# A change to a kernel

A Trainium2 kernel in raw Bass. Each change is traced through the code before it is run; then its result is given, and at the end why.

## The inputs

From the reference program:

~~~python
D_MODEL = 1024
BATCH = 1
SEQ = 512
DEPTH = 2
A_GROUPS = 8
A_GROUP_DIM = 64
A_WIDTH = A_GROUPS * A_GROUP_DIM
A_CHUNK = 128
B_HEADS = 8
B_HEAD_DIM = 64
B_WIDTH = B_HEADS * B_HEAD_DIM
B_BRANCHES = ((128, 1), (512, 4), (2048, 16))
B_BLOCK = 128
C_HEADS = 4
C_DK = 128
C_DV = 256
C_GATE_RANK = 16
C_TAU = 16.0
C_CHUNK = 64
D_FF = 2816
CONV_W = 3
EPS = 1e-6
NEG = -1e30
N_EVEN = (DEPTH + 1) // 2
N_ODD = DEPTH // 2
EVEN_IN = 2 * A_WIDTH + 3 * B_WIDTH
ODD_IN = 2 * C_HEADS * C_DK + 2 * C_HEADS * C_DV + C_GATE_RANK
N_HEADS_ATTN = 8
HEAD_DIM = 64
N_KV_GROUPS = 2
HEADS_PER_GROUP = N_HEADS_ATTN // N_KV_GROUPS
D_ATTN = N_HEADS_ATTN * HEAD_DIM
D_KV = N_KV_GROUPS * HEAD_DIM
D_CONV = D_MODEL - D_ATTN
CONV_WIDTH = 3
CMP_BLOCK = 32
CMP_STRIDE = 16
CMP_OVERLAP = CMP_BLOCK // CMP_STRIDE
CMP_HIDDEN = 256
SEL_BLOCK = 64
SEL_RATIO = SEL_BLOCK // CMP_STRIDE
N_SELECT = 16
WINDOW = 512
Q_BLOCK = 128
ROPE_THETA = 500000.0
ROPE_DIM = HEAD_DIM // 4
NEG_INF = -1e30
def setup_inputs(seed=0):
    out = dict(first_inputs(seed))
    for name, value in second_inputs(seed + 1).items():
        if name != "x":
            out[name + "_2"] = value
    return out
def setup_inputs(seed=0):
    import zlib
    import numpy as np
    out = dict(_drawn_inputs(seed))
    spreads = {}
    factors = {'ev_a_ln_b': 8.0,
     'ev_q_g': 5.195,
     'ev_k_g': 4.489,
     'ffn_conv_b': 4.357,
     'cmp_pe_k_2': 8.0,
     'cmp_pe_v_2': 2.941,
     'ffn2_norm_post_2': 2.714}
    for name, (base, spread) in spreads.items():
        noise = np.random.default_rng([zlib.crc32(name.encode()), seed]).standard_normal(out[name].shape)
        drawn = base * np.exp(spread * noise) if base else spread * noise
        out[name] = __import__('jax').numpy.asarray(drawn.astype(out[name].dtype))
    for name, factor in factors.items():
        out[name] = (out[name] * factor).astype(out[name].dtype)
    return out
~~~

## The kernel

This version passes the check below. Parts that the changes do not touch are left out, as marked.

~~~python
from contextlib import ExitStack
import numpy as np
import concourse.bass as bass
from concourse import mybir
F32 = mybir.dt.float32
F32R = mybir.dt.float32r
I32 = mybir.dt.int32
ALU = mybir.AluOpType
ACT = mybir.ActivationFunctionType
AX = mybir.AxisListType
P = 128
T = 512
D = 1024
KT = D // P
FF = 2816
# ... lines 16 to 19 left out
CW = 256
HD = 64
CHUNK = KT * CW
RING = 4
# ... lines 24 to 27 left out
TT = T // P
N_NORMS = 10
N_POST = 6
PC = {}
def _columns():
    at = 0
# ... lines 34 to 41 left out
EVEN_IN = 10
ODD_IN = 13
B_IN = 16
# ... lines 45 to 50 stand in the diff
        self.n, self.per, self.i = {}, {}, None
        self.chunk = self.group = self.flip = 0
    def slot(self, ahead=0):
        return (self.group + self.flip + ahead) % 2
    def __call__(self, sem, k=1):
# ... lines 56 to 58 left out
    def skip(self, sem, k=1):
        self.n[id(sem)] = self.n.get(id(sem), 0) + k
    def loop(self, eng, trips, body):
        before, marks = dict(self.n), (self.chunk, self.group)
        body(Nowhere(), 0)
        per = {k: v - before.get(k, 0) for k, v in self.n.items() if v != before.get(k, 0)}
        moved = (self.chunk - marks[0], self.group - marks[1])
        self.n, (self.chunk, self.group) = dict(before), marks
        with eng.Fori(0, trips, 1) as i:
            self.per, self.i = per, i
            body(eng, i)
        self.per, self.i = {}, None
        self.n = {**before, **{k: before.get(k, 0) + trips * v for k, v in per.items()}}
        self.chunk, self.group = marks[0] + trips * moved[0], marks[1] + trips * moved[1]
# ... lines 73 to 84 left out
class Core:
    def __init__(self, nc, ctx):
        self.nc = nc
        def at(name, shape, offset, dt=F32, parts=P):
            t = nc.alloc_sbuf_tensor_at(name, [parts, *shape], dt, offset=offset)
            n = -(-int(np.prod(shape)) * 4 // 32) * 32
            return t, offset + n
# ... lines 92 to 97 left out
        MH = o
        self.hid_hi, o = at("hid_hi", [FT, T], MH, F32R)
        ML = o
        self.hid_lo, o = at("hid_lo", [FT, T], ML, F32R)
        RAW = o
        self.stage, o = at("stage", [RING, CHUNK], RAW)
        self.w_lo, _ = at("w_lo", [RING, KT, CW], RAW, F32R)
        self.w_hi, o = at("w_hi", [RING, KT, CW], o, F32R)
        self.rstd, o = at("rstd", [T], o)
        self.acc, o = at("acc", [2, T], o)
# ... lines 108 to 111 left out
        self.diag, _ = at("diag", [TT, P], o)
        self.gate, o = at("gate", [2, T + 2], o)
        self.par, o = at("par", [PCOLS], o)
        self.ident, o = at("ident", [P], o)
# ... lines 116 to 122 left out
        self.y, _ = at("y", [KT, T], HH)
        M1, M2 = MH + 8 * T * 4, ML + 8 * T * 4
        self.ev_qk, _ = at("ev_qk", [8, T], M1)
        self.ev_u, _ = at("ev_u", [4, T], M1 + 16384)
        self.ev_mask, _ = at("ev_mask", [T], M1 + 24576)
        self.tri, _ = at("tri", [P], M1 + 26624)
        self.ev_vx, _ = at("ev_vx", [TT, 512], M2)
        self.ev_bs, _ = at("ev_bs", [4, P], M2 + 8192)
        self.ev_vtok, _ = at("ev_vtok", [TT, 512], M2 + 16384)
        self.ev_ws, _ = at("ev_ws", [8, P], M2 + 24576)
        self.ev_mix, _ = at("ev_mix", [4, T], ML + 8192)
        self.ev_p = [at(f"ev_p{i}", [2, T], o)[0] for i, o in enumerate((M2, M2 + 4096, M2 + 10240))]
        self.ev_pT, _ = at("ev_pT", [2, 2, T], HL)
        self.od_q, _ = at("od_q", [4, T], M1)
        self.od_k, _ = at("od_k", [4, T], M1 + 8192)
        self.od_b, _ = at("od_b", [T], M1 + 16384)
        self.od_e1, _ = at("od_e1", [T], M1 + 18432)
        self.od_e2, _ = at("od_e2", [T], M1 + 20480)
        self.od_e3, _ = at("od_e3", [T], M1 + 22528)
        self.od_s0, _ = at("od_s0", [4, CW], M1 + 24576)
        self.od_vtok, _ = at("od_vtok", [TT, 1024], M2)
        self.od_at, _ = at("od_at", [TT, P], M2 + 18432)
        self.od_ga, _ = at("od_ga", [T], M2 + 20480)
        self.od_reset, _ = at("od_reset", [T], M2 + 22528)
        self.od_wa, _ = at("od_wa", [512], M2 + 24576)
        self.od_mask, _ = at("od_mask", [P], M2 + 26624, I32)
        self.od_decays, _ = at("od_decays", [4, 8], M2 + 27648)
        self.od_kstoks, _ = at("od_kstoks", [4, T], ML + 8192)
        self.od_s1, _ = at("od_s1", [3, CW], MH + 12288)
        self.od_t1, _ = at("od_t1", [T], ML)
        self.od_t2, _ = at("od_t2", [T], ML + 2048)
# ... lines 154 to 160 stand in the diff
        self.b_amask, _ = at("b_amask", [T], MH + 4160)
        self.b_den, _ = at("b_den", [4, 4], M1 + 24064)
        self.b_nmax, _ = at("b_nmax", [4, 4], M1 + 24128)
        self.b_cst, _ = at("b_cst", [2, 16], M1 + 24192)
# ... lines 165 to 172 stand in the diff
        self.b_w2k, _ = at("b_w2k", [2, P], M2 + 24576)
        self.b_w2v, _ = at("b_w2v", [2, HD], M2 + 25600)
        self.b_hT, _ = at("b_hT", [2, 2, 4, 32], M2 + 26112)
        self.b_kc, _ = at("b_kc", [32], M2 + 28160)
        self.b_va, _ = at("b_va", [2, TT, 2, HD], MH)
        self.b_cos, _ = at("b_cos", [T], MH + 4160)
        self.b_g, _ = at("b_g", [TT, 24], MH + 6208)
        self.b_identr, _ = at("b_identr", [P], MH + 7104, F32R)
        self.b_valid, _ = at("b_valid", [1], MH + 7616)
        self.b_sin, _ = at("b_sin", [T], MH + 8192)
        self.b_ang, _ = at("b_ang", [T], MH + 10240)
        self.b_pos, _ = at("b_pos", [T], MH + 12288, I32)
# ... lines 185 to 191 stand in the diff
        self.m = [self.mp[i // 2][:, i % 2, :] for i in range(4)]
        self.score_slot = {}
        self.result_slot = {}
        def sem(name):
            return ctx.enter_context(nc.semaphore(name))
# ... lines 197 to 210 left out
        self.w_lo_done = sem("w_lo_done")
        self.chunk_done = sem("chunk_done")
        self.group_taken = sem("group_taken")
# ... lines 214 to 235 left out
        self.tok_ready = sem("tok_ready")
        self.tok_copied = sem("tok_copied")
# ... lines 238 to 277 left out
        self.b_masks_loaded = sem("b_masks_loaded")
        self.w2_loaded = sem("w2_loaded")
        self.angle_ready = sem("angle_ready")
        self.trig_ready = sem("trig_ready")
        self.kc_taken = sem("kc_taken")
        self.pairs_loaded = sem("pairs_loaded")
# ... lines 284 to 291 stand in the diff
        self.cmp_hT = sem("cmp_hT")
        self.cmp_out = sem("cmp_out")
        self.cmp_copied = sem("cmp_copied")
# ... lines 295 to 319 left out
        self.a_gate_exp = sem("a_gate_exp")
# ... lines 321 to 338 left out
        self.w_loaded = [ctx.enter_context(nc.semaphore(f"w_loaded{i}")) for i in range(RING)]
# ... lines 340 to 344 left out
def chunk_products(pe, n, c, acc, hi, lo, nk, k0=0, start=True, stop=True, wait_k=None, mt=2, at={}):
    s = n.chunk % RING
    if n.chunk > 1:
        pe.wait_ge(c.w_lo_done, n(c.w_lo_done))
    for k in range(nk):
# ... lines 350 to 355 left out
        if wait_k is not None:
# ... lines 357 to 363 left out
    last.then_inc(c.chunk_done, 1)
    n.chunk += 1
def token_products(pe, n, c, acc, at={}):
# ... lines 367 to 383 left out
def group_slot(pe, n, c):
    if n.group >= 2:
        pe.wait_ge(c.group_taken, n(c.group_taken))
    n.group += 1
    return c.ps[n.slot(-1)]
# ... lines 389 to 400 left out
        last = pe.matmul(bank[:, i:i + 1], src[:, i * P:(i + 1) * P], ones[:, 0:1],
                         start=start and i == 0, stop=stop and i == TT - 1)
# ... lines 403 to 409 left out
        last = pe.transpose(bank[:, i * P:(i + 1) * P], cols[:, i:i + 1].to_broadcast([P, P]), c.ident[:, :])
# ... lines 411 to 416 left out
def first_pair(pe, n, c, accs):
    slots = [n.chunk % RING, (n.chunk + 1) % RING]
    pe.wait_ge(c.w_lo_done, n(c.w_lo_done, 2))
    for k in range(KT):
# ... lines 421 to 429 left out
        for j in range(2):
# ... lines 431 to 433 left out
            if k == KT - 1:
                last.then_inc(c.chunk_done, 1)
    n.chunk += 2
def first_chunk(pe, n, c, acc):
    s = n.chunk % RING
    pe.wait_ge(c.w_lo_done, n(c.w_lo_done))
# ... lines 440 to 449 left out
    last.then_inc(c.chunk_done, 1)
    n.chunk += 1
def chunk_halves(pe, n, c, acc, hi, lo, nk, k0, start, mid):
    s = n.chunk % RING
    pe.wait_ge(c.w_lo_done, n(c.w_lo_done))
    for m in range(2):
# ... lines 456 to 463 left out
        last.then_inc((c.bank0_done, c.chunk_done)[m], 1)
    n.chunk += 1
def keep_busy(pe, c, k):
    for _ in range(k):
# ... lines 468 to 479 left out
    chunk_products(pe, n, c, slot_after_extra(pe, n, c), c.h_hi, c.h_lo, KT, at={1: lambda: spread(pe, n, c)})
    chunk_products(pe, n, c, slot_after_extra(pe, n, c), c.h_hi, c.h_lo, KT)
    def pair(e, i):
        for _ in range(2):
# ... lines 484 to 489 left out
        acc = group_slot(pe, n, c)
# ... lines 491 to 499 left out
def out_tensor(pe, n, c):
    def two_groups(e, i):
        for _ in range(2):
            chunk_products(e, n, c, group_slot(e, n, c), c.hid_hi, c.hid_lo, KT)
    chunk_products(pe, n, c, group_slot(pe, n, c), c.hid_hi, c.hid_lo, KT, wait_k=c.hid_lo_done)
    chunk_products(pe, n, c, group_slot(pe, n, c), c.hid_hi, c.hid_lo, KT)
    chunk_products(pe, n, c, group_slot(pe, n, c), c.hid_hi, c.hid_lo, KT)
    chunk_products(pe, n, c, group_slot(pe, n, c), c.hid_hi, c.hid_lo, KT)
def split_next(act, n, c):
    s = n.chunk % RING
# ... lines 510 to 515 stand in the diff
    act.activation(c.col[:, 0:4], c.m[0][:, 0:4], ACT.Sqrt, bias=c.eps, scale=1.0 / D).then_inc(c.std_ready, 1)
def norm_copy(act, n, c):
    n.skip(c.acc_ready, 2)
    norm_std(act, n, c)
    act.wait_ge(c.spread_ready, n(c.spread_ready))
    act.activation(c.rstd[:, :], c.m[1][:, :], ACT.Copy).then_inc(c.rstd_copied, 1)
def next_h_scalar(act, n, c, m, ready, norm):
    if ready is not None:
        act.wait_ge(ready, n(ready))
    for j in range(2):
        col = PC["norm"] + norm * 8
        act.activation(tile(c.h_hi, 2 * m + j), tile(c.x, 2 * m + j), ACT.Copy,
                       scale=c.par[:, bass.ds(col + 2 * m + j, 1)]).then_inc(c.h_hi_done, 1)
# ... lines 529 to 531 left out
def ffn_in_scalar(act, n, c, conv):
    def pair(e, i, last=False):
        e.wait_ge(c.gate_ready, n(c.gate_ready))
        if conv is not None:
            for j in range(2):
                f = 2 * i + j
                col = PC["fcw"] + conv * FT * 3
                e.activation(c.sq[:, j, :], c.gate[:, j, 0:T], ACT.Identity,
                             bias=c.par[:, bass.ds(PC["fcb"] + conv * FT + f, 1)],
                             scale=c.par[:, bass.ds(col + f, 1)]).then_inc(c.conv_tap, 1)
# ... lines 542 to 549 left out
        e.activation(two(c.hid_hi, i), c.val[:, :, :], ACT.Copy).then_inc(c.hid_hi_done, 1)
# ... lines 551 to 557 left out
def result_scalar(act, n, c, chunks, norm, post):
# ... lines 559 to 564 left out
    for m in range(4):
        for _ in range(chunks):
            split_next(act, n, c)
        acc = c.ps[(c.result_slot[post] + m) % 2]
        if m < 3:
            act.wait_ge(c.chunk_done, n.chunk - AHEAD)
# ... lines 571 to 576 left out
        else:
# ... lines 578 to 581 left out
            act.wait_ge(c.chunk_done, n.chunk - AHEAD)
# ... lines 583 to 688 left out
        acc = c.ps[n.slot()]
# ... lines 690 to 756 left out
    def z(**kw):
        chunk_products(pe, n, c, group_slot(pe, n, c), c.h_hi, c.h_lo, KT, **kw)
    def zv(at={}):
# ... lines 760 to 828 left out
    z(at={4: lambda: sum_squares(pe, n, c), 6: lambda: spread(pe, n, c)})
    z(at={3: head_norm})
    z(at={3: head_norm, 5: row_sums})
    zv(at={3: head_norm})
    zv(at={3: head_norm})
# ... lines 834 to 846 left out
def even_scalar(act, n, c, norm, a, out):
# ... lines 848 to 879 left out
    def gelu(j):
        act.wait_ge(c.group_taken, n(c.group_taken))
        u = c.ev_u[:, 2 * j:2 * j + 2, :]
        act.activation(u, u, ACT.Gelu).then_inc(c.gelu_ready, 1)
# ... lines 884 to 938 left out
def even_vector(dve, n, c, norm):
    rstd = over_tiles(c.rstd[:, :])
    def take(dst):
        dve.wait_ge(c.chunk_done, n(c.chunk_done))
        dve.tensor_tensor(dst, c.ps[n.slot()][:, :, :], rstd, ALU.mult).then_inc(c.group_taken, 1)
        n.group += 1
        n.skip(c.group_taken)
# ... lines 946 to 1072 left out
def odd_tensor(pe, n, c, norm):
# ... lines 1074 to 1086 left out
    def kv(h, js):
# ... lines 1088 to 1130 left out
    def z(**kw):
        chunk_products(pe, n, c, group_slot(pe, n, c), c.h_hi, c.h_lo, KT, **kw)
    def zv(at={}):
# ... lines 1134 to 1136 left out
    z(at={**norm_hooks(pe, n, c), 7: lambda: logits(0)})
    z()
    z(at={4: lambda: turn(0), 5: lambda: logits(1)})
# ... lines 1140 to 1142 left out
    z(at={5: lambda: turn_out(0)})
    zv({0: lambda: turn(3), 2: lambda: attn(1), 5: lambda: late_kv(1), 7: lambda: output(1)})
    z(at={5: lambda: turn_out(1)})
    zv({2: lambda: attn(2), 5: lambda: late_kv(2), 7: lambda: output(2)})
    z(at={3: lambda: turn_out(2), 5: lambda: attn(3), 7: lambda: late_kv(3)})
    z(at={1: lambda: output(3), 6: lambda: turn_out(3)})
    out_tensor(pe, n, c)
def odd_scalar(act, n, c, norm, a, out):
# ... lines 1151 to 1178 left out
    def features(h):
        act.wait_ge(c.o_turned, n(c.o_turned))
        for k in range(2):
            last = act.activation(head_out(c, h)[:, k, :], c.m[1 + k][:, :], ACT.Copy,
                                  scale=c.par[:, PC["hg"] + k:PC["hg"] + k + 1])
# ... lines 1184 to 1237 left out
def odd_vector(dve, n, c, norm):
    def take(dst, part=P, mt=2):
        dve.wait_ge(c.chunk_done, n(c.chunk_done))
        dve.tensor_tensor(dst, c.ps[n.slot()][0:part, 0:mt, :], over_tiles(c.rstd[0:part, :], mt), ALU.mult)\
            .then_inc(c.group_taken, 1)
        n.group += 1
        dve.wait_ge(c.group_taken, n(c.group_taken))
# ... lines 1245 to 1312 left out
    def low(h):
        o = head_out(c, h)
        dve.wait_ge(c.hid_hi_done, n(c.hid_hi_done))
        for k in range(2):
            dve.tensor_tensor(c.hid_lo[:, 2 * h + k, :], o[:, k, :], c.hid_hi[:, 2 * h + k, :].bitcast(F32),
                              ALU.subtract).then_inc(c.hid_lo_done, 1)
# ... lines 1319 to 1364 left out
N_CMP = 31
BOTH = 2 * N_CMP
# ... lines 1367 to 1384 left out
    i, _, brs = STEPS[s]
    w = (i + 1) * P
    return c.b_p[:, s % 3, hh, r * w:(r + 1) * w]
# ... lines 1388 to 1413 stand in the diff
        if kv == 0:
            for k in range(2):
                last = pe.matmul(c.m[3][:, 0:BOTH], c.b_w2k[:, k, :], c.b_hT[:, k, :, 0, 0:N_CMP],
                                 start=k == 0, stop=k == 1)
        else:
            for g in range(2):
                for k in range(2):
                    last = pe.matmul(c.m[3][:, g * HD:(g + 1) * HD], c.b_hT[:, k, g, :, :], c.b_w2v[:, k, :],
                                     start=k == 0, stop=k == 1)
        last.then_inc(c.cmp_out, 1)
    def turn_k():
# ... lines 1425 to 1438 stand in the diff
    def gates_turn():
        pe.wait_ge(c.gates_taken, n(c.gates_taken))
        for t in range(TT):
            last = pe.transpose(c.m[1][:, t * 24:(t + 1) * 24], c.acc[0:24, 0, t * P:(t + 1) * P],
                                c.ident[0:24, 0:24])
        last.then_inc(c.gates_turned, 1)
    def scores(s):
        i, m, brs = STEPS[s]
        w = (i + 1) * P
        bank = score_view(c, l, s)
        if s < 3:
            pe.wait_ge(c.group_taken, n.group - (s < 2))
# ... lines 1451 to 1467 left out
    def values(s):
        i, m, brs = STEPS[s]
        pe.wait_ge(c.a_copied, 50 * l + 2 * s + 4)
        for r, br in enumerate(brs):
            for j in range(i + 1):
                t = r * (i + 1) + j
                for hh in range(2):
                    last = pe.matmul(c.m[2 + i % 2][HD * hh:HD * hh + HD, m * P:(m + 1) * P],
                                     c.b_va[:, br, j, hh, :], c.b_pT[:, s % 2, hh, t * P:(t + 1) * P],
                                     start=False, stop=group_ends(s) and r == len(brs) - 1 and j == i)
# ... lines 1478 to 1484 stand in the diff
                for hh in range(2):
                    rows = slice(HD * hh, HD * hh + HD)
# ... lines 1487 to 1517 left out
    first_pair(pe, n, c, [group_slot(pe, n, c), extra_slot(n, c)])
# ... lines 1519 to 1546 stand in the diff
    compressed_prob_turn()
    z()
    c.score_slot[l] = n.slot(1)
    z(at={4: lambda: scores(0), 6: lambda: scores(1)})
# ... lines 1551 to 1563 left out
    def half(acc, s, k0, start, stop, at={}):
# ... lines 1565 to 1583 left out
    pe.wait_ge(c.w_lo_done, n(c.w_lo_done))
    pe.wait_ge(c.hid_lo_done, n(c.hid_lo_done, 4))
    half(accs[0], slots[0], 4, True, False, at={7: o_sums})
    pe.wait_ge(c.w_lo_done, n(c.w_lo_done))
    half(accs[1], slots[1], 4, True, False, at={6: o_spread})
    first = n(c.hid_lo_done, 4) - 4
    tile_done = {k: (lambda k=k: pe.wait_ge(c.hid_lo_done, first + k + 1)) for k in range(4)}
    for j in range(2):
        half(accs[j], slots[j], 0, False, True, at=tile_done if j == 0 else {}).then_inc(c.chunk_done, 1)
# ... lines 1593 to 1596 left out
def nsa_scalar(act, n, c, l, norm, post, a, out):
# ... lines 1598 to 1602 left out
    act.dma_start(c.b_turn[:, :], a["b_turn"]).then_inc(c.turn_loaded, 16)
# ... lines 1604 to 1680 stand in the diff
    act.activation(c.b_p[:, 2, :, :], c.b_p[:, 2, :, :], ACT.Exp).then_inc(c.a_cmp_exp, 1)
    split_next(act, n, c)
    for hh in range(2):
        act.wait_ge(c.a_probT, 50 * l + hh + 1)
        act.activation(c.b_pcT[:, hh, :], c.m[hh][:, :], ACT.Copy).then_inc(c.a_copied, 1)
# ... lines 1686 to 1688 left out
    for s in range(N_STEPS + 4):
        if s >= 4 and group_ends(s - 4):
            i = STEPS[s - 4][0]
            bank = c.m[2 + i % 2][:, :].rearrange("p (m q) -> p m q", m=4)
# ... lines 1693 to 1696 left out
            act.activation(c.sq[:, 0, :].rearrange("p (m q) -> p m q", m=4), bank, ACT.Square).then_inc(c.a_oT, 1)
            groups += 1
        if 2 <= s < N_STEPS + 2:
            i, m, brs = STEPS[s - 2]
            w = (i + 1) * P * len(brs)
            for hh in range(2):
                act.wait_ge(c.a_probT, 50 * l + 2 * s - 2 + hh + 1)
                act.activation(c.b_pT[:, (s - 2) % 2, hh, 0:w], c.m[hh][:, 0:w], ACT.Copy).then_inc(c.a_copied, 1)
# ... lines 1705 to 1732 left out
    act.activation(c.col[:, 0:4], c.m[0][:, 0:4], ACT.Sqrt, bias=c.eps, scale=1.0 / 512).then_inc(c.half_std, 1)
# ... lines 1734 to 1740 stand in the diff
        dve.wait_ge(c.chunk_done, n(c.chunk_done))
        dve.scalar_tensor_tensor(dst, (c.mp[1] if extra else c.ps[n.slot()])[:, :, :], scale, over_tiles(c.rstd[:, :]),
                                 ALU.mult, ALU.mult).then_inc(c.group_taken, 1)
        n.group += 1
        n.flip += extra
        dve.wait_ge(c.group_taken, n(c.group_taken))
    def signal(sem):
        dve.memset(c.stat[:, 8:9], 0.0).then_inc(sem, 1)
# ... lines 1749 to 1751 left out
    def angle(t, quarter):
# ... lines 1753 to 1760 left out
        dve.tensor_scalar(t[:, :], t[:, :], -3.1415925, None, ALU.max).then_inc(c.angle_ready, 1)
    def rope_k(b):
# ... lines 1763 to 1765 left out
        dve.tensor_tensor(c.b_ang[:, :], c.m[1][:, :], c.b_sin[:, :], ALU.mult).then_inc(c.rope_read, 1)
        dve.wait_ge(c.rope_read, n(c.rope_read))
        step(dve.tensor_tensor(k, k, c.b_ang[:, :], ALU.add))
# ... lines 1769 to 1775 stand in the diff
        dve.wait_ge(c.rope_read, n(c.rope_read))
        dve.wait_ge(c.nsa_step, n(c.nsa_step))
        q = c.b_qr[:, 2 * j:2 * j + 2, :]
# ... lines 1779 to 1785 stand in the diff
                e = c.par[:, PC["pe"] + 32 * l + 16 * kv + 8 * half:][:, 0:8]
# ... lines 1787 to 1801 stand in the diff
        for m in (2 * j, 2 * j + 1):
            w = [c.par[:, PC["cw"] + 12 * l + 4 * k + m:][:, 0:1] for k in range(3)]
            step(dve.tensor_scalar(c.b_y[:, m, :], u[:, m % 2, :], w[2], None, ALU.mult))
# ... lines 1805 to 1817 stand in the diff
    norm_recip(dve, n, c)
    take(c.sq[:, :, :])
    signal(c.kc_taken)
# ... lines 1821 to 1823 left out
    dve.memset(c.b_kc[:, N_CMP:32], 0.0).then_inc(c.zeros_ready, 1)
# ... lines 1825 to 1828 left out
    angle(c.b_cos, 0.25)
# ... lines 1830 to 1848 stand in the diff
    n.group += 1
# ... lines 1850 to 1864 stand in the diff
    cst = c.b_cst[:, :, :].rearrange("p b r -> p (b r)")
# ... lines 1866 to 1900 left out
    for s in range(N_STEPS + 5):
# ... lines 1902 to 1905 left out
        if s < N_STEPS:
# ... lines 1907 to 1909 left out
            if s == 0:
                dve.wait_ge(c.b_masks_loaded, 48 * (l + 1))
# ... lines 1912 to 1946 left out
    for m in range(TT + 1):
# ... lines 1948 to 1951 left out
        if m >= 1:
            dve.wait_ge(c.a_val, 4 * l + m)
            dve.wait_ge(c.hid_hi_done, n(c.hid_hi_done))
            dve.tensor_tensor(c.hid_lo[:, m - 1, :], c.b_oT[:, m - 1, :], c.hid_hi[:, m - 1, :].bitcast(F32),
                              ALU.subtract).then_inc(c.hid_lo_done, 1)
    result_vector(dve, n, c, 1, norm, post)
def build(nc, a, out, plan, n_chunks):
    ctx = ExitStack()
    with ctx:
        c = Core(nc, ctx)
        block = ctx.enter_context(nc.Block())
        def each_chunk(eng, n, body):
            for s in range(RING):
                body(eng, s, s, True)
            rounds = n_chunks // RING
            n.loop(eng, rounds - 1, lambda e, i: [body(e, RING * (i + 1) + s, s, False) for s in range(RING)])
            for s in range(n_chunks % RING):
                body(eng, rounds * RING + s, s, False)
        @block.sync
        def _(sp):
# ... lines 1972 to 1983 left out
            def load(e, chunk, s, first):
                if first and s < 2:
                    return
                if not first:
                    e.wait_ge(c.chunk_done, n(c.chunk_done))
# ... lines 1989 to 1994 stand in the diff
            def low_part(e, chunk, s, first):
                if first and s == 0:
                    for p in range(PARTS):
                        e.wait_ge(c.part_hi, p + 1)
                        e.tensor_tensor(c.w_lo[:, 0, p, :], c.stage[:, 0, p * PART:(p + 1) * PART],
                                        c.w_hi[:, 0, p, :].bitcast(F32), ALU.subtract).then_inc(c.part_lo, 1)
                    return
                if first and s == 1:
                    for p in range(HALF):
                        e.wait_ge(c.part_hi, PARTS + p + 1)
                        k = slice(2 * p, 2 * p + 2)
                        e.tensor_tensor(c.w_lo[:, 1, k, :].rearrange("p k n -> p (k n)"),
                                        c.stage[:, 1, 2 * p * PART:2 * (p + 1) * PART],
                                        c.w_hi[:, 1, k, :].rearrange("p k n -> p (k n)").bitcast(F32),
                                        ALU.subtract).then_inc(c.part_lo, 1)
                    return
                e.wait_ge(c.w_hi_done, n(c.w_hi_done))
                for k in range(0, KT, 2):
                    last = e.tensor_tensor(c.w_lo[:, s, k:k + 2, :].rearrange("p k n -> p (k n)"),
                                           c.stage[:, s, k * CW:(k + 2) * CW],
# ... lines 2015 to 2021 stand in the diff
            for kind, kw in plan:
                TENSOR[kind](pe, n, c, **kw)
        @block.scalar
        def _(act):
# ... lines 2026 to 2028 left out
            act.dma_start(c.ident[:, :], a["ident"]).then_inc(c.ident_loaded, 16)
# ... lines 2030 to 2038 left out
def first_scalar(act, n, c, norm, a, out):
# ... lines 2040 to 2042 left out
    for k in range(PARTS):
# ... lines 2044 to 2047 left out
        act.activation(c.w_hi[:, 0, k, :], c.stage[:, 0, k * PART:(k + 1) * PART], ACT.Copy).then_inc(c.part_hi, 1)
    for p in range(HALF):
        if p % 2 == 0:
            act.wait_ge(c.w1_part[p // 2], 16)
        act.activation(c.w_hi[:, 1, 2 * p:2 * p + 2, :].rearrange("p k n -> p (k n)"),
                       c.stage[:, 1, 2 * p * PART:2 * (p + 1) * PART], ACT.Copy).then_inc(c.part_hi, 1)
# ... lines 2054 to 2059 left out
def first_vector(dve, n, c, norm):
    for k in range(KT):
        col = PC["norm"] + norm * 8 + k
        dve.wait_ge(c.h_hi_done, n(c.h_hi_done))
        dve.scalar_tensor_tensor(c.h_lo[:, k, :], c.x[:, k, :], c.par[:, col:col + 1],
                                 c.h_hi[:, k, :].bitcast(F32), ALU.mult, ALU.subtract).then_inc(c.h_lo_done, 1)
# ... lines 2066 to 2100 left out
        after = 4 + 3 * (l + 1) if l == 0 else None
# ... lines 2102 to 2105 left out
def weight_chunks(w):
    rows, cols = w.shape
    out = np.zeros((cols // CW, P, KT, CW), np.float32)
    k = rows // P
    out[:, :, :k] = w.reshape(k, P, cols // CW, CW).transpose(2, 1, 0, 3)
    return out.reshape(-1, P, CHUNK)
def padded(w):
    return np.concatenate([w, np.zeros((w.shape[0], CW - w.shape[1]), np.float32)], axis=1)
def ffn_chunks(gate, up, down):
    g, u = weight_chunks(gate), weight_chunks(up)
    both = np.stack([g, u], axis=1).reshape(-1, P, CHUNK)
    parts = [weight_chunks(down[D * j:min(D * (j + 1), FF)]) for j in range(3)]
    return [both, np.stack(parts, axis=1).reshape(-1, P, CHUNK)]
def all_chunks(a):
# ... lines 2120 to 2128 left out
    for l in range(2):
# ... lines 2130 to 2133 left out
        g = np.concatenate([g[..., 0].reshape(D, 8), g[..., 1:].transpose(0, 2, 1, 3).reshape(D, 16)], axis=1)
        bg, cg, xc = w[:, 1304:1816], w[:, 1816:2328], w[:, 2328:]
# ... lines 2136 to 2146 stand in the diff
    par = np.zeros((P, PCOLS), np.float32)
    def put(name, off, v):
# ... lines 2149 to 2171 left out
def constants():
# ... lines 2173 to 2189 left out
    return dict(
        ident=np.eye(P, dtype=np.float32), ones=np.ones((P, P), np.float32),
# ... lines 2192 to 2195 left out
        b_valid=(q >= 31).astype(np.float32), b_turn=turn)
# ... lines 2197 to 2221 left out
~~~

## The check

Each version is built for the chip and then run in the instruction-level simulator with its race detector on. The run must end, and the outputs must be finite and agree with the reference within bounds. A version can fail by a data race, a semaphore race, a deadlock, NaN or inf, wrong values, a read of memory that it has not written, or a refusal by the build. The simulator fills memory that was never written with NaN and refuses most reads of bytes that still belong to an earlier tile. The race detector takes semaphore waits and drains, with what follows from them, as order. Queue order serves between TensorE's matmuls and transposes, except in the row-tile case below; on another engine it does not order a compute instruction's write after an earlier compute instruction's read, whatever the distance. It also counts as data races, when nothing orders them, two engines on one PSUM bank and 32-partition quadrant, reads included; two matmuls from different row tiles of one tiling mode into one bank and quadrant; and two Pool instructions in which different Q7 cores both read or both write the same 16 partitions, the cores being counted from each operand's start partition. A wait on an engine's compute instruction covers its earlier compute instructions. Most reads of SBUF or PSUM bytes last written under another tensor's name are refused, padding included.

## Change 1, to the kernel above

~~~diff
--- before.py
+++ after.py
@@ -45,6 +45,9 @@
 OUT = 4
 FFN_IN = 2 * FPAIRS
 FFN_DOWN = 12
+FFN = FFN_IN + FFN_DOWN
+RAW_CHUNKS = [EVEN_IN + ODD_IN + 2 * OUT + 3 * FFN + l * (B_IN + OUT + 2 * FFN) + i for l in range(2)
+              for i in (5, 6, 10, 11)]
 N_CHUNKS = EVEN_IN + OUT + ODD_IN + OUT + 2 * (B_IN + OUT) + 6 * (FFN_IN + FFN_DOWN)
 class Count:
     def __init__(self):
@@ -154,7 +157,6 @@
         self.od_r, _ = at("od_r", [8, T], MH)
         self.b_q, _ = at("b_q", [4, T], M1)
         self.b_qr, _ = at("b_qr", [4, T], M1 + 8192)
-        self.b_flat, _ = at("b_flat", [1024], M1 + 12288)
         self.b_u = [at("b_u0", [2, T], M1 + 20480)[0], at("b_u1", [2, T], ML + 8192)[0]]
         self.b_vbd, _ = at("b_vbd", [2, 4, HD], M1 + 16384)
         self.b_pcT, _ = at("b_pcT", [2, T], M1 + 18432)
@@ -165,8 +167,7 @@
         self.b_k, _ = at("b_k", [2, T], M1 + 24576)
         self.b_cmask0, _ = at("b_cmask0", [TT, 4, 32], M1 + 24576)
         self.b_r, _ = at("b_r", [2, 2, T], M2)
-        self.b_a_hi, _ = at("b_a_hi", [2, 16 * 64], M2 + 8192, F32R)
-        self.b_a_lo, _ = at("b_a_lo", [2, 16 * 64], M2 + 16384, F32R)
+        self.b_a, _ = at("b_a", [2, 16 * 64], M2 + 8192)
         self.b_p, _ = at("b_p", [3, 2, T], M2)
         self.b_pT, _ = at("b_pT", [2, 2, T], M2 + 12288)
         self.b_oT, _ = at("b_oT", [4, T], M2 + 20480)
@@ -185,7 +186,7 @@
         self.b_turn, _ = at("b_turn", [P], MH + 14336)
         self.b_y, _ = at("b_y", [4, T], ML)
         self.b_kv, _ = at("b_kv", [2, T], ML + 8192)
-        self.b_h = [at("b_h0", [CW], ML + 12288)[0], at("b_h1", [CW], ML + 15360)[0]]
+        self.b_h, _ = at("b_h", [CW], ML + 12288)
         self.b_cmask, _ = at("b_cmask", [TT, 4, 32], ML + 13312, F32R)
         self.ps = [nc.alloc_psum_tensor(f"main{i}", [P, 2, T], F32) for i in range(2)]
         self.mp = [nc.alloc_psum_tensor(f"misc{i}", [P, 2, T], F32) for i in range(2)]
@@ -284,8 +285,6 @@
         self.gates_turned = sem("gates_turned")
         self.gates_taken = sem("gates_taken")
         self.a_ready = sem("a_ready")
-        self.a_hi_done = sem("a_hi_done")
-        self.a_lo_done = sem("a_lo_done")
         self.cmp_taken = sem("cmp_taken")
         self.cmp_gelu = sem("cmp_gelu")
         self.cmp_turned = sem("cmp_turned")
@@ -510,6 +509,10 @@
     act.wait_ge(c.w_loaded[s], n(c.w_loaded[s], 16))
     act.activation(c.w_hi[:, s, :, :].rearrange("p k n -> p (k n)"), c.stage[:, s, :], ACT.Copy)\
         .then_inc(c.w_hi_done, 1)
+    n.chunk += 1
+def leave_raw(n, c):
+    assert n.chunk in RAW_CHUNKS
+    n.skip(c.w_loaded[n.chunk % RING], 16)
     n.chunk += 1
 def norm_std(act, n, c):
     act.wait_ge(c.ssq_ready, n(c.ssq_ready))
@@ -1388,26 +1391,25 @@
 def nsa_tensor(pe, n, c, l, norm, post):
     def z(**kw):
         chunk_products(pe, n, c, group_slot(pe, n, c), c.h_hi, c.h_lo, KT, **kw)
-    def compressed(kv):
-        acc = group_slot(pe, n, c)
-        pe.wait_ge(c.a_lo_done, n(c.a_lo_done))
-        for half in range(2):
-            s = n.chunk % RING
-            pe.wait_ge(c.w_lo_done, n(c.w_lo_done))
-            for k in range(KT):
-                j = KT * half + k
-                x = [t[:, kv, j * BOTH:(j + 1) * BOTH] for t in (c.b_a_hi, c.b_a_lo)]
-                w = [t[:, s, k, :] for t in (c.w_hi, c.w_lo)]
-                for q, (a, b) in enumerate(((1, 0), (0, 1), (0, 0))):
-                    last = pe.matmul(acc[0:BOTH, 0, 0:CW], x[a], w[b], start=j == 0 and q == 0,
-                                     stop=j == 15 and q == 2)
-            last.then_inc(c.chunk_done, 1)
-            n.chunk += 1
-    def compressed_turn(kv):
+    def compressed(half):
+        if half == 0:
+            pe.wait_ge(c.a_ready, n(c.a_ready, 4))
+        for chunk in (n.chunk, n.chunk + 1):
+            assert chunk in RAW_CHUNKS
+            s = chunk % RING
+            pe.wait_ge(c.w_loaded[s], 16 * (chunk // RING + (s >= 2)))
+        for k in range(KT):
+            j = KT * half + k
+            for kv in range(2):
+                last = pe.matmul(c.m[2][HD * kv:HD * kv + HD, 0:CW], c.b_a[:, kv, j * BOTH:j * BOTH + HD],
+                                 c.stage[:, (n.chunk + kv) % RING, k * CW:(k + 1) * CW], start=j == 0,
+                                 stop=j == 15)
+        last.then_inc(c.chunk_done, 2)
+        n.chunk += 2
+    def compressed_turn():
         pe.wait_ge(c.cmp_gelu, n(c.cmp_gelu))
         for k in range(2):
-            last = pe.transpose(c.m[3][:, k * BOTH:(k + 1) * BOTH], c.b_h[kv][0:BOTH, k * P:(k + 1) * P],
-                                c.ident[0:BOTH, 0:BOTH])
+            last = pe.transpose(c.m[3][:, k * P:(k + 1) * P], c.b_h[:, k * P:(k + 1) * P], c.ident[:, :])
         last.then_inc(c.cmp_turned, 1)
     def compressed_out(kv):
         pe.wait_ge(c.cmp_hT, n(c.cmp_hT))
@@ -1425,14 +1427,14 @@
         pe.wait_ge(c.kv_taken, n(c.kv_taken))
         pe.matmul(c.m[1][:, :], c.b_turn[:, :], c.b_kv[:, 0, :], start=True, stop=True)\
             .then_inc(c.rope_ps, 1)
-    def turn_v():
+    def turn_v(bank):
         for t in range(TT):
-            last = pe.transpose(c.m[3][:, t * P:(t + 1) * P], c.b_kv[:, 1, t * P:(t + 1) * P], c.ident[:, :])
+            last = pe.transpose(bank[:, t * P:(t + 1) * P], c.b_kv[:, 1, t * P:(t + 1) * P], c.ident[:, :])
         last.then_inc(c.tok_ready, 1)
     def turn_q(j):
         pe.wait_ge(c.q_taken, n(c.q_taken))
         for k in range(2):
-            last = pe.matmul(c.m[1 - j + k][:, :], c.b_turn[:, :], c.b_q[:, 2 * j + k, :], start=True, stop=True)
+            last = pe.matmul(c.m[k][:, :], c.b_turn[:, :], c.b_q[:, 2 * j + k, :], start=True, stop=True)
         last.then_inc(c.rope_ps, 1)
     def rope_was_read():
         pe.wait_ge(c.rope_read, n(c.rope_read))
@@ -1478,7 +1480,7 @@
         if group_ends(s):
             last.then_inc(c.a_pv, 1)
     def compressed_scores():
-        pe.wait_ge(c.cmp_copied, 2 * l + 1)
+        pe.wait_ge(c.cmp_copied, 2 * l + 2)
         pe.wait_ge(c.masks_turned, 2 * (l + 1))
         for i in range(TT):
             for m in range(4):
@@ -1519,28 +1521,18 @@
     chunk_products(pe, n, c, slot_after_extra(pe, n, c), c.h_hi, c.h_lo, KT, at={1: lambda: spread(pe, n, c)})
     chunk_products(pe, n, c, slot_after_extra(pe, n, c), c.h_hi, c.h_lo, KT)
     pe.wait_ge(c.turn_loaded, 16 * (l + 1))
-    z(at={2: lambda: (turn_k(), turn_v())})
+    z(at={2: lambda: (turn_k(), turn_v(c.m[3]))})
     compressed(0)
     z()
-    rope_was_read()
-    turn_q(0)
-    pe.wait_ge(c.tok_copied, n(c.tok_copied))
-    compressed_turn(0)
+    z(mt=1, at={3: lambda: (rope_was_read(), turn_q(0))})
+    z(at={3: lambda: (rope_was_read(), turn_k(), turn_v(c.m[0])), 7: lambda: (rope_was_read(), gates_turn())})
     compressed(1)
-    compressed_out(0)
-    z(mt=1)
-    pe.wait_ge(c.cmp_copied, n(c.cmp_copied))
-    compressed_turn(1)
-    def values_out():
-        pe.wait_ge(c.cmp_copied, n(c.cmp_copied))
-        turn_v()
-    z(at={1: lambda: (rope_was_read(), turn_k()), 3: lambda: compressed_out(1), 6: values_out})
-    rope_was_read()
-    gates_turn()
-    z()
+    def turn_hidden():
+        pe.wait_ge(c.tok_copied, n(c.tok_copied, 2))
+        compressed_turn()
+    z(at={3: turn_hidden, 5: lambda: compressed_out(0), 7: lambda: compressed_out(1)})
     pe.wait_ge(c.a_gate_exp, l + 1)
     turn_q(1)
-    pe.wait_ge(c.tok_copied, n(c.tok_copied))
     compressed_scores()
     z()
     rope_was_read()
@@ -1604,77 +1596,71 @@
     act.wait_ge(c.spread_ready, n(c.spread_ready))
     act.activation(c.rstd[:, :], c.m[1][:, :], ACT.Copy).then_inc(c.rstd_copied, 1)
     split_next(act, n, c)
-    act.dma_start(c.b_cmask0[:, :, :, :], a["b_cmask"]).then_inc(c.b_masks_loaded, 16)
-    act.dma_start(c.b_valid[:, :], a["b_valid"]).then_inc(c.b_masks_loaded, 16)
-    act.dma_start(c.b_w2k[:, :, :], a["w2k"][l]).then_inc(c.w2_loaded, 16)
-    act.dma_start(c.b_w2v[:, :, :], a["w2v"][l]).then_inc(c.w2_loaded, 16)
     act.wait_ge(c.kc_taken, n(c.kc_taken))
     for par in range(2):
         for g in range(2):
             act.dma_start(c.b_r[64 * par:64 * par + 64, :, g, 0:T - par],
                           c.sq[64 * g:64 * g + 64, :, par:T]).then_inc(c.pairs_loaded, 16)
+    act.dma_start(c.b_cmask0[:, :, :, :], a["b_cmask"]).then_inc(c.b_masks_loaded, 16)
+    act.dma_start(c.b_valid[:, :], a["b_valid"]).then_inc(c.b_masks_loaded, 16)
+    act.dma_start(c.b_w2k[:, :, :], a["w2k"][l]).then_inc(c.w2_loaded, 16)
+    act.dma_start(c.b_w2v[:, :, :], a["w2v"][l]).then_inc(c.w2_loaded, 16)
+    def token_values(b, bank):
+        act.wait_ge(c.tok_ready, n(c.tok_ready))
+        act.activation(c.b_va[:, b, :, :, :], bank[:, :].rearrange("p (t g d) -> p t g d", t=TT, g=2),
+                       ACT.Copy).then_inc(c.tok_copied, 1)
+    def gelu():
+        act.wait_ge(c.cmp_taken, n(c.cmp_taken))
+        act.activation(c.b_h[:, :], c.b_h[:, :], ACT.Gelu_apprx_tanh).then_inc(c.cmp_gelu, 1)
+    def turned_h(kv):
+        if kv == 0:
+            act.wait_ge(c.cmp_turned, n(c.cmp_turned))
+        for k in range(2):
+            last = act.activation(
+                c.b_hT[:, k, :, :, 0:N_CMP],
+                c.m[3][:, P * k + HD * kv:P * k + HD * kv + BOTH].rearrange("p (g n) -> p g n", g=2).unsqueeze(2)
+                .to_broadcast([P, 2, 4, N_CMP]), ACT.Copy)
+        last.then_inc(c.cmp_hT, 1)
+    def trig(t):
+        act.wait_ge(c.angle_ready, n(c.angle_ready))
+        act.activation(t[:, :], t[:, :], ACT.Sin).then_inc(c.trig_ready, 1)
+    split_next(act, n, c)
+    leave_raw(n, c)
+    leave_raw(n, c)
+    trig(c.b_cos)
     act.wait_ge(c.b_masks_loaded, n(c.b_masks_loaded, 32))
     n.skip(c.b_masks_loaded, 16)
     act.activation(c.b_identr[:, :], c.ident[:, :], ACT.Copy).then_inc(c.masks_turned, 1)
     act.activation(c.b_cmask[:, :, :, :], c.b_cmask0[:, :, :, :], ACT.Copy)\
         .then_inc(c.masks_turned, 1)
-    def token_values(b):
-        act.wait_ge(c.tok_ready, n(c.tok_ready))
-        act.activation(c.b_va[:, b, :, :, :], c.m[3][:, :].rearrange("p (t g d) -> p t g d", t=TT, g=2),
-                       ACT.Copy).then_inc(c.tok_copied, 1)
-    def rounded(kv):
-        act.wait_ge(c.a_ready, n(c.a_ready, 2))
-        act.activation(c.b_a_hi[:, kv, 0:16 * BOTH], c.b_flat[:, 0:16 * BOTH], ACT.Copy)\
-            .then_inc(c.a_hi_done, 1)
-    def gelu(kv):
-        act.wait_ge(c.cmp_taken, n(c.cmp_taken))
-        act.activation(c.b_h[kv][0:BOTH, :], c.b_h[kv][0:BOTH, :], ACT.Gelu_apprx_tanh).then_inc(c.cmp_gelu, 1)
-    def turned_h():
-        act.wait_ge(c.cmp_turned, n(c.cmp_turned))
-        for k in range(2):
-            last = act.activation(
-                c.b_hT[:, k, :, :, 0:N_CMP],
-                c.m[3][:, k * BOTH:(k + 1) * BOTH].rearrange("p (g n) -> p g n", g=2).unsqueeze(2)
-                .to_broadcast([P, 2, 4, N_CMP]), ACT.Copy)
-        last.then_inc(c.cmp_hT, 1)
-    def trig(t):
-        act.wait_ge(c.angle_ready, n(c.angle_ready))
-        act.activation(t[:, :], t[:, :], ACT.Sin).then_inc(c.trig_ready, 1)
-    split_next(act, n, c)
-    split_next(act, n, c)
-    trig(c.b_cos)
-    split_next(act, n, c)
-    rounded(0)
-    token_values(0)
-    split_next(act, n, c)
-    rounded(1)
+    token_values(0, c.m[3])
     split_next(act, n, c)
     split_next(act, n, c)
     trig(c.b_sin)
-    gelu(0)
+    split_next(act, n, c)
+    leave_raw(n, c)
+    leave_raw(n, c)
+    token_values(1, c.m[0])
+    split_next(act, n, c)
+    act.wait_ge(c.gates_turned, n(c.gates_turned))
+    act.activation(c.b_g[:, :, :].rearrange("p t h -> p (t h)"), c.m[1][:, 0:TT * 24], ACT.Exp, scale=-1.0)\
+        .then_inc(c.a_gate_exp, 1)
+    gelu()
     split_next(act, n, c)
     act.wait_ge(c.zeros_ready, l + 1)
-    turned_h()
-    split_next(act, n, c)
+    turned_h(0)
     act.wait_ge(c.cmp_out, n(c.cmp_out))
     for g in range(2):
         r = slice(HD * g, HD * g + HD)
         last = act.activation(c.b_kc[r, 0:N_CMP], c.m[3][r, g * N_CMP:(g + 1) * N_CMP], ACT.Copy)
     last.then_inc(c.cmp_copied, 1)
-    gelu(1)
-    split_next(act, n, c)
-    turned_h()
-    split_next(act, n, c)
+    turned_h(1)
     act.wait_ge(c.cmp_out, n(c.cmp_out))
     for m in range(4):
         r = slice(32 * m, 32 * m + 32)
         last = act.activation(c.b_vbd[r, :, m, :], c.m[3][r, 0:P].rearrange("p (g d) -> p g d", g=2), ACT.Copy)
     last.then_inc(c.cmp_copied, 1)
-    token_values(1)
-    split_next(act, n, c)
-    act.wait_ge(c.gates_turned, n(c.gates_turned))
-    act.activation(c.b_g[:, :, :].rearrange("p t h -> p (t h)"), c.m[1][:, 0:TT * 24], ACT.Exp, scale=-1.0)\
-        .then_inc(c.a_gate_exp, 1)
+    split_next(act, n, c)
     split_next(act, n, c)
     act.wait_ge(c.a_cmp_sub, l + 1)
     act.dma_start(c.b_amask[:, :], a["b_amask"]).then_inc(c.b_masks_loaded, 16)
@@ -1734,7 +1720,7 @@
     for m in range(4):
         act.wait_ge(c.a_val, 4 * l + m + 1)
         act.activation(c.hid_hi[:, m, :], c.b_oT[:, m, :], ACT.Copy).then_inc(c.hid_hi_done, 1)
-    n.skip(c.group_taken, 14)
+    n.skip(c.group_taken, 12)
     result_scalar(act, n, c, 1, norm, post)
 def nsa_vector(dve, n, c, l, norm, post):
     def take(dst, scale=1.0, extra=False):
@@ -1769,7 +1755,7 @@
     def rope_q(j):
         dve.wait_ge(c.rope_ps, n(c.rope_ps))
         for k in range(2):
-            last = dve.tensor_tensor(c.b_qr[:, 2 * j + k, :], c.m[1 - j + k][:, :], c.b_sin[:, :], ALU.mult)
+            last = dve.tensor_tensor(c.b_qr[:, 2 * j + k, :], c.m[k][:, :], c.b_sin[:, :], ALU.mult)
         last.then_inc(c.rope_read, 1)
         dve.tensor_tensor(c.gate[:, :, 0:T], c.b_q[:, 2 * j:2 * j + 2, :], over_tiles(c.b_cos[:, :]), ALU.mult)\
             .then_inc(c.nsa_step, 1)
@@ -1779,7 +1765,7 @@
         step(dve.tensor_tensor(q, q, c.gate[:, :, 0:T], ALU.add))
     def flat(kv):
         for g in range(2):
-            o = c.b_flat[:, 0:16 * BOTH].rearrange("p (j g n) -> p j g n", j=16, g=2)[:, :, g, :]
+            o = c.b_a[:, kv, 0:16 * BOTH].rearrange("p (j g n) -> p j g n", j=16, g=2)[:, :, g, :]
             src = c.b_r[:, kv, g, :].rearrange("p (n j t) -> p j n t", n=32, j=8)
             for half in range(2):
                 x = src[:, :, half:half + N_CMP, 0]
@@ -1787,15 +1773,6 @@
                 last = dve.tensor_tensor(o[:, 8 * half:8 * half + 8, :], x,
                                          e.unsqueeze(2).to_broadcast([P, 8, N_CMP]), ALU.add)
             last.then_inc(c.a_ready, 1)
-        dve.wait_ge(c.a_ready, n(c.a_ready, 2))
-        dve.wait_ge(c.a_hi_done, n(c.a_hi_done))
-        w = slice(0, 16 * BOTH)
-        dve.tensor_tensor(c.b_a_lo[:, kv, w], c.b_flat[:, w], c.b_a_hi[:, kv, w].bitcast(F32), ALU.subtract)\
-            .then_inc(c.a_lo_done, 1)
-        if kv == 0:
-            dve.wait_ge(c.a_lo_done, n(c.a_lo_done))
-        else:
-            n.skip(c.a_lo_done)
     def conv(j):
         u = c.b_u[j]
         step(dve.tensor_tensor(u[:, :, :], u[:, :, :], c.val[:, :, :], ALU.mult))
@@ -1805,13 +1782,10 @@
             for k, s in ((1, 1), (0, 2)):
                 step(dve.scalar_tensor_tensor(c.b_y[:, m, s:], u[:, m % 2, 0:T - s], w[k],
                                               c.b_y[:, m, s:], ALU.mult, ALU.add))
-    def hidden(kv):
+    def hidden():
         n.skip(c.chunk_done)
         dve.wait_ge(c.chunk_done, n(c.chunk_done))
-        dve.tensor_copy(c.b_h[kv][0:BOTH, :], c.ps[n.slot()][0:BOTH, 0, 0:CW]).then_inc(c.group_taken, 1)
-        n.group += 1
-        dve.wait_ge(c.group_taken, n(c.group_taken))
-        signal(c.cmp_taken)
+        dve.tensor_copy(c.b_h[:, :], c.m[2][:, 0:CW]).then_inc(c.cmp_taken, 1)
     def gated(j):
         y = c.b_y[:, 2 * j:2 * j + 2, :]
         step(dve.tensor_tensor(y, y, c.val[:, :, :], ALU.mult))
@@ -1830,19 +1804,19 @@
     take(c.b_kv[:, :, :])
     signal(c.kv_taken)
     dve.wait_ge(c.pairs_loaded, n(c.pairs_loaded, 64))
+    dve.memset(c.b_a[:, :, 16 * BOTH:16 * BOTH + 2], 0.0)
     flat(0)
+    flat(1)
     take(c.val[:, :, :])
-    flat(1)
     take(c.b_q[:, 0:2, :], HD ** -0.5)
     signal(c.q_taken)
     angle(c.b_sin, 0.0)
-    hidden(0)
     dve.wait_ge(c.trig_ready, n(c.trig_ready, 2))
     rope_k(0)
+    n.skip(c.chunk_done, 2)
     take(c.b_kv[:, :, :])
     signal(c.kv_taken)
     rope_q(0)
-    hidden(1)
     dve.wait_ge(c.chunk_done, n(c.chunk_done))
     dve.tensor_tensor(c.acc[0:24, 0, :], c.ps[n.slot()][0:24, 0, :], c.rstd[0:24, :], ALU.mult)\
         .then_inc(c.group_taken, 1)
@@ -1850,15 +1824,16 @@
     dve.wait_ge(c.group_taken, n(c.group_taken))
     signal(c.gates_taken)
     rope_k(1)
-    conv(0)
     take(c.b_q[:, 2:4, :], HD ** -0.5)
     signal(c.q_taken)
+    hidden()
+    conv(0)
+    take(c.b_u[1][:, :, :])
     dve.wait_ge(c.a_gate_exp, l + 1)
     g = c.b_g[:, :, :].rearrange("p t h -> p (t h)")
     step(dve.tensor_scalar(g, g, 1.0, None, ALU.add))
     step(dve.reciprocal(g, g))
     step(dve.tensor_scalar(c.b_g[:, 0, 0:8], c.b_g[:, 0, 0:8], c.b_valid[:, 0:1], None, ALU.mult))
-    take(c.b_u[1][:, :, :])
     rope_q(1)
     cells = c.mp[1][:, :, :].rearrange("p b (r k) -> p (b r) k", k=32)
     prob = c.b_p[:, 2, :, :].rearrange("p b (r k) -> p (b r) k", k=32)
@@ -1989,6 +1964,22 @@
                 e.dma_start(c.stage[:, s, :], a["w"][bass.ds(chunk, 1), :, :]
                             .rearrange("o p n -> (o p) n")).then_inc(c.w_loaded[s], 16)
             each_chunk(sp, n, load)
+        def each_split(eng, n, body):
+            lo = RING
+            for s in range(RING):
+                body(eng, s, s, True)
+            for hi in (*RAW_CHUNKS, n_chunks):
+                while lo < hi and lo % RING:
+                    body(eng, lo, lo % RING, False)
+                    lo += 1
+                rounds = (hi - lo) // RING
+                if rounds > 1:
+                    n.loop(eng, rounds, lambda e, i: [body(e, None, s, False) for s in range(RING)])
+                    lo += rounds * RING
+                while lo < hi:
+                    body(eng, lo, lo % RING, False)
+                    lo += 1
+                lo = hi + 1
         @block.gpsimd
         def _(pool):
             n = Count()
@@ -2015,7 +2006,7 @@
                                            c.w_hi[:, s, k:k + 2, :].rearrange("p k n -> p (k n)").bitcast(F32),
                                            ALU.subtract)
                 last.then_inc(c.w_lo_done, 1)
-            each_chunk(pool, n, low_part)
+            each_split(pool, n, low_part)
         @block.tensor
         def _(pe):
             n = Count()
@@ -2136,11 +2127,10 @@
         cmp = {x: [weight_chunks(a[f"cmp_w1_{x}_2"][l][D * h:D * (h + 1)]) for h in range(2)] for x in "kv"}
         wo = a["w_out_2"][l]
         wo = np.concatenate([wo[:512].reshape(2, 4, HD, D).transpose(1, 0, 2, 3).reshape(512, D), wo[512:]])
-        parts = [w[:, 512:768], cg[:, :CW], w[:, 768:1024], xc[:, :CW], q[:, :CW], None, w[:, 1024:1280], None,
-                 padded(g), q[:, CW:], cg[:, CW:], xc[:, CW:], bg, wo]
-        kinds = iter("kv")
+        parts = [w[:, 512:768], cg[:, :CW], w[:, 768:1024], xc[:, :CW], q[:, :CW], 0, w[:, 1024:1280],
+                 padded(g), q[:, CW:], 1, cg[:, CW:], xc[:, CW:], bg, wo]
         for part in parts:
-            out += cmp[next(kinds)] if part is None else [weight_chunks(part)]
+            out += [cmp[x][part] for x in "kv"] if isinstance(part, int) else [weight_chunks(part)]
         out += ffn_chunks(*(a[f"ffn2_w_{x}_2"][l] for x in ("gate", "up", "down")))
     return np.concatenate(out + [np.zeros((AHEAD, P, CHUNK), np.float32)])
 def parameters(a):
~~~

### Trace

1. Hunks in order.
- `RAW_CHUNKS` is added, four indices per layer.
- `b_flat`, `b_a_hi`, `b_a_lo` become one F32 `b_a` at M2+8192; the two `b_h` become one at ML+12288.
- `a_hi_done`, `a_lo_done` go.
- `leave_raw` is added on the scalar side.
- `compressed(half)` multiplies `b_a` with `stage` into `m[2]`, with `chunk_done` +2. `compressed_turn` moves 128 rows.
- `turn_v` takes a bank, `turn_q` uses `m[k]`, `compressed_scores` waits 2l+2.
- The tensor, scalar and vector orders of `nsa_*` change; the skip of `group_taken` is 12.
- Pool walks `each_split`; weight parts are reordered.

2. Chunk numbering. FFN = 22+12 = 34. The base is 10+13+8+102 = 133 for l=0 and 221 for l=1. Parts give 0 k/v, 1 cg, 2 kv, 3 xc, 4 q, 5-6 compressed half 0 (k, v), 7 kv, 8 gates, 9 q, 10-11 half 1, 12 cg, 13 xc, 14-15 bg. Tensor order: pair 0-1, then 2, 3, z=4, `compressed(0)`=5-6, z=7, `mt=1` z=8, z=9, `compressed(1)`=10-11, z=12. These agree. Scalar: splits 3, 4, leave 5-6, splits 7, 8, 9, leave 10-11, splits 12-15, the same end as the old twelve splits. The assertion in `leave_raw` also guards this.

3. Does Pool skip exactly the raw chunks? From lo=4, hi=138: 33 rounds reach 136, then 136 and 137; lo=139, nothing, lo=140; 140-142, lo=144, nothing, lo=145. Then 145-147, 19 rounds from 148 to 224, 224, 225, lo=227, 228; 228-230; 232; 233. With 277 chunks: 233-235, 9 rounds to 272, then 273-274. `chunk=None` reaches only non-first bodies, which use `s`. Scalar omits the same `w_hi_done` increments and PE the same `w_lo_done` waits.

4. Raw load wait: `16 * (chunk // RING + (s >= 2))`. Slots 0 and 1 get their first chunk through part semaphores (`first and s < 2` returns). Chunk 138, slot 2: loads 2, 6, ..., 138 number 35 = 34+1. Chunk 144, slot 0: loads 4, ..., 144 number 36. Chunk 143, slot 3: 36. Scalar later waits for the next load of each slot with the 16 skipped; that load is issued only after `chunk_done`, which PE raises after its own wait, so increments cannot mix.

5. Is `stage` intact? `w_lo` shares its bytes. Load 5 waits for chunk 1 done, so Pool's earlier `w_lo` write is past, and the whole slot is rewritten under `stage`. Reload 9 waits for `chunk_done` 6; the +2 arrives on the last matmul of 5-6, so neither slot is replaced early.

6. Operands of `compressed`. Stationary `b_a[:, kv, j*62 : j*62+64]`, moving F32 `stage` 256 wide, both K=128; outputs are partitions 0-63 and 64-127 of `m[2]`, two column tiles. For j=15 the columns are 930-993; `flat` writes 0-991 and the memset writes 992-993. For smaller j the extra two columns are finite entries of j+1, which reach only rows 62, 63, 126, 127. PE waits `a_ready` 4, that is two g times two kv, and the memset precedes those on the Vector engine. Slot `(n.chunk + kv)` picks k then v, matching `[cmp[x][part] for x in "kv"]`.

7. Can the sum in `m[2]` survive from chunk 5 to 11? `start=j == 0` occurs only in half 0. As the Trainium skill's PSUM page states, a first matmul clears bits in its bank on the quadrants written, so kv=0 clears 0-63 and kv=1 clears 64-127, apart. Between halves PE writes `m[0]`, `m[1]` and the main banks; `turn_v(c.m[3])` came earlier, in another bank. The extra group in `mp[1]` must be taken first; its exact line is left out, but chunk order places it before chunk 2's take, and `flat` follows that.

8. Vector counts: takes wait `chunk_done` 1, 2, 3, 4, 5; skip 2; then 8, 9, 10; `hidden` skips one and waits 12; `b_u[1]` waits 13. Groups now exclude the hidden result on both PE and Vector, so `slot` parity agrees. Groups are 0-4, 7-9, 12-15: twelve, the new skip.

9. Banks `m[0]` and `m[1]`. `rope_was_read` runs before `turn_q(0)` (`rope_k(0)`), before the second `turn_k` and `turn_v(c.m[0])` (`rope_q(0)`), and before `gates_turn` (`rope_k(1)`). `rope_q(0)` signals on its last read, covering `m[0]`. `turn_q(1)` rewrites both: `tok_copied` 2 was waited in `turn_hidden`, and `a_gate_exp` covers the Exp read.

10. Bank `m[3]`. `turn_hidden` waits both token copies. The turned hidden state has k in columns 0-61 and 128-189, v in 64-125 and 192-253. `compressed_out(0)` writes columns 0-61 after `cmp_hT`; `turned_h(1)` reads 64-125 and 192-253 afterwards. Does the `start` there spoil v? The PSUM page says only bits are cleared, not data. `compressed_out(1)` waits the second `cmp_hT`, which follows the scalar copy of `b_kc` too. `b_hT` is rewritten only after `cmp_out`. `compressed_scores` at 2l+2 follows every reader of `m[3]`, and `hidden`'s read of `m[2]` through `cmp_taken` and the gelu.

11. SBUF overlaps. `b_a` fills M2+8192 to M2+16384, clear of `b_r` below and `b_w2k` at M2+24576; `b_p[2]` is written after the scores. `b_h` ends at ML+13312, where `b_cmask` begins. `b_k` overlays `b_cmask0`: `rope_k(0)` follows `trig_ready` 2, and the sine comes after the mask copy on scalar. `b_u[1]` overlays `b_kv`: its take needs chunk 12, past the chunk 9 turns.

12. Deadlock? Scalar splits 7 and 8 need chunks 3 and 4; the sine then frees `rope_k(0)`, needed in chunk 8. Split 9 needs chunks 5-6, which need only `flat` and loads. Gates need chunk 8 and chunk 9's hook. `gelu` needs chunk 11 and `hidden`; `hidden` comes before the take of 12, so PE's hook in chunk 12 is served. Split 13 needs chunk 9, 14 needs chunk 10, 15 needs chunk 11. No cycle appears. The w2 loads now follow `kc_taken`; the wait on `w2_loaded` is in left-out lines. A wait after the kc signal is harmless; PE cannot have waited before its first pair, since even the old loads followed `spread_ready`.

13. Weighing. No fault was found. The riskiest access is PE reading `stage` directly; it is closed by the `w_loaded` wait and by reload waiting on `chunk_done`. Next comes v surviving in `m[3]`, closed by step 10. Residual doubt lies in the unseen `w2_loaded` wait and in the increment of 2, on which the Trainium skill's overview speaks of compute increments of 1. The forecast is a pass.

Verdict before the run: it passes the check (chance of passing: 82 in 100).

### Result

The version failed with a data race.

~~~text
RaceCondition: Single-core race (core 0)
READ(b_w2k_119) without proper synchronization with prior op WRITE(b_w2k_119) that updates w2_loaded to 16, but this READ only waited on w2_loaded >= 0. The prior op is SDMA packets on HWDGE queue of Activation (qActDynamicHW) engines 0,1,2,3,4,5,6,7,8,9,10,11,12,13,14,15 (#18 on engine 0).
Prior Instruction I-13694 : ACT DMACopy out=[dt.float32@b_w2k_119_set:[[256, 128], [1, 256]]] in=[dt.float32@in_w2k_set:[[256, 128], [1, 256]]] queue=qActDynamicHW mode=Copy oob_is_err=True cce_op=AluOpType.bypass single_packet=False ant_dge_precooked=True  update:S[w2_loaded]+=16
Current Instruction I-6779 :  PE Matmult wait:S[cmp_hT]>=1 out=[dt.float32@misc1_set+512:[[1024, 128], [1, 62]]] in=[dt.float32@b_hT_121_set:[[512, 128], [128, 2], [1, 31]], dt.float32@b_w2k_119_set:[[256, 128], [1, 128]]] start_tensor_calc=True stop_tensor_calc=False tile_size=(128, 128) tile_position=(0, 0) 
~~~

## Trying a fix

The message says that the Tensor engine's matmul, waiting `cmp_hT` >= 1, reads `b_w2k` with nothing ordering it after the Activation queue's DMA, which brings `w2_loaded` to 16; its known count there is 0. This is `compressed_out(0)` in layer 0. Its only printed wait is `cmp_hT`, and no printed line waits on `w2_loaded`. Before the change both w2 loads were issued ahead of the four pair loads on the same queue. The Vector engine's wait for `pairs_loaded` 64 then likely covered them, as each engine's semaphore write follows its earlier data writes. The change moved the w2 loads behind the pair loads, so that wait no longer covers them. A repair has to order both weight reads after both loads. An explicit wait for 32 per layer in `compressed_out` covers `b_w2k` and `b_w2v` and keeps the new issue order. The moved mask loads already have the scalar wait on `b_masks_loaded`.

~~~diff
--- before.py
+++ after.py
@@ -1413,4 +1413,5 @@
         last.then_inc(c.cmp_turned, 1)
     def compressed_out(kv):
+        pe.wait_ge(c.w2_loaded, 32 * (l + 1))
         pe.wait_ge(c.cmp_hT, n(c.cmp_hT))
         if kv == 0:
~~~

Each layer adds 16 twice to `w2_loaded`, so 32 * (l + 1) counts both loads before either product reads them. The loads are issued well before the scalar engine reaches `turned_h(0)` and depend on nothing that `compressed_out` frees, so no cycle arises; layer 1's increments come after layer 0's waits. The risk is an increment of `w2_loaded` in left-out lines, or a second fault behind this one in the reworked order of banks. A pass is more likely than not. Chance of passing: 77 in 100.

The patched version passed the check.

The run confirms that the wait cures the reported race and that the reordered loads can stay; the patched version was not run on a chip. The two loads share one semaphore, so the wait holds `compressed_out(0)` for both, though it reads only `b_w2k`; its repeat in `compressed_out(1)` adds no order. That the old protection ran through the pair loads was called likely, and no run tested that part alone. No other printed place needs mending.

## Why change 1 failed

A read of data that a DMA on the Activation queue brings needs a wait that covers that DMA's completion. By the Trainium skill's DMA page, an increment lands only after every earlier write of its SDMA engine. Before the change the weight loads came first on the queue, and each pair load, with 64 partitions, runs on all 16 engines as they do. The Vector engine's wait on the pair loads therefore covered the weights, and it reached the Tensor engine through the `a_lo_done` wait in `compressed`, ahead of `compressed_out`. A chip is exposed too; the long gap may hide it (not run).

The trace in hindsight. Step 12 went wrong: "The w2 loads now follow `kc_taken`; the wait on `w2_loaded` is in left-out lines." That wait was assumed. The diff's context ends `compressed_out` at its `cmp_hT` wait and the printed kernel continues with `if kv == 0:`, so no such wait stands at the reader. Step 12 treated the moved DMAs only as a deadlock question; no step asked what ordered the `b_w2k` write before its first read. Listing the DMAs issued after the last `pairs_loaded` one, and the semaphore that each reader waits on, would have shown the gap.

Step 13 then named "the unseen `w2_loaded` wait" as mere residual doubt and forecast a pass.

Step 3 has a slip: ten rounds from 236 cover up to 275, so only 276 remains, not "273-274". `each_split` is unaffected.

To carry over. When a change reorders DMAs on one issuing queue, check for each moved DMA whether its reader waits on that DMA's own semaphore or was relying on a wait for a later DMA that now comes earlier.
